# A change to a kernel

A Trainium2 kernel in raw Bass. Each change is traced through the code before it is run; then its result is given, and at the end why.

## The inputs

From the reference program:

~~~python
D_MODEL = 1024
BATCH = 1
SEQ = 1024
DEPTH = 2
DEC_BATCH = 1
DEC_SEQ = 32
PAST_LEN = 512
CHUNK = 64
N_MIXERS = 2
N_ATT = (DEPTH + N_MIXERS - 1) // N_MIXERS
N_REC = DEPTH // N_MIXERS
EPS = 1e-6
N_HEADS = 8
ATT_WIDTH = D_MODEL
HEAD_DIM = ATT_WIDTH // N_HEADS
N_KV_HEADS = 2
GROUP = N_HEADS // N_KV_HEADS
KV_WIDTH = N_KV_HEADS * HEAD_DIM
IDX_HEADS = 8
IDX_DIM = 128
MAX_SELECT = 256
QBLK = 128
ROPE_THETA = 10000.0
ATT_SCALE = HEAD_DIM ** -0.5
IDX_SCALE = (IDX_HEADS * IDX_DIM) ** -0.5
ATT_IN = 2 * ATT_WIDTH + 2 * KV_WIDTH + IDX_HEADS * IDX_DIM + IDX_DIM + IDX_HEADS
REC_HEADS = 8
REC_DK = 128
REC_DV = D_MODEL // REC_HEADS
REC_KW = REC_HEADS * REC_DK
REC_WIDTH = REC_HEADS * REC_DV
REC_IN = 2 * REC_KW + 2 * REC_WIDTH
kernel_name = 'dsa_hgrn2_streaming_step'
_drawn_inputs = setup_inputs
def setup_inputs(seed: int = 0) -> dict:
    key = jax.random.key(seed)
    ks = jax.random.split(key, 14)
    nrm = lambda kk, shape, scale: jax.random.normal(kk, shape, jnp.float32) * scale
    return {
        'x_prompt': nrm(ks[0], (BATCH, SEQ, D_MODEL), 1.0),
        'x_sample': nrm(ks[1], (DEC_BATCH, DEC_SEQ, D_MODEL), 1.0),
        'cache_k': nrm(ks[2], (N_ATT, DEC_BATCH, PAST_LEN, N_KV_HEADS, HEAD_DIM), 1.0),
        'cache_v': nrm(ks[3], (N_ATT, DEC_BATCH, PAST_LEN, N_KV_HEADS, HEAD_DIM), 1.0),
        'cache_kidx': nrm(ks[4], (N_ATT, DEC_BATCH, PAST_LEN, IDX_DIM), 1.0),
        'state_rec': nrm(ks[5], (N_REC, DEC_BATCH, REC_HEADS, REC_DK, REC_DV), 0.3),
        'norm_w': 1.0 + nrm(ks[6], (DEPTH, D_MODEL), 0.02),
        'final_norm_w': 1.0 + nrm(ks[7], (D_MODEL,), 0.02),
        'att_w_in': nrm(ks[8], (N_ATT, D_MODEL, ATT_IN), D_MODEL ** -0.5),
        'att_w_out': nrm(ks[9], (N_ATT, ATT_WIDTH, D_MODEL), ATT_WIDTH ** -0.5),
        'rec_w_in': nrm(ks[10], (N_REC, D_MODEL, REC_IN), D_MODEL ** -0.5),
        'rec_w_out': nrm(ks[11], (N_REC, REC_WIDTH, D_MODEL), REC_WIDTH ** -0.5),
        'rec_gnorm_w': 1.0 + nrm(ks[12], (N_REC, REC_HEADS, REC_DV), 0.02),
        'rec_lb_logits': nrm(ks[13], (N_REC, REC_KW), 0.5),
    }
def setup_inputs(seed=0):
    import zlib
    import numpy as np
    out = dict(_drawn_inputs(seed))
    spreads = {}
    factors = {'state_rec': 7.621, 'final_norm_w': 2.863, 'rec_gnorm_w': 5.538}
    for name, (base, spread) in spreads.items():
        noise = np.random.default_rng([zlib.crc32(name.encode()), seed]).standard_normal(out[name].shape)
        drawn = base * np.exp(spread * noise) if base else spread * noise
        out[name] = __import__('jax').numpy.asarray(drawn.astype(out[name].dtype))
    for name, factor in factors.items():
        out[name] = (out[name] * factor).astype(out[name].dtype)
    return out
~~~

## The kernel

This version passes the check below. Parts that the changes do not touch are left out, as marked.

~~~python
from contextlib import ExitStack
import numpy as np
import concourse.bass as bass
from concourse import mybir
ALU = mybir.AluOpType
ACT = mybir.ActivationFunctionType
AX = mybir.AxisListType
F32 = mybir.dt.float32
F32R = mybir.dt.float32r
BF16 = mybir.dt.bfloat16
U32 = mybir.dt.uint32
U8 = mybir.dt.uint8
P = 128
D = 1024
KT = D // P
SEQ, DEC, PAST = 1024, 32, 512
T = SEQ + DEC
NT = (T + P - 1) // P
SAMPLE = NT - 1
CW = T // 3
EPS = 1e-6
# ... lines 22 to 38 left out
REC_TILES = [(_part, _head) for _head in range(RH) for _part in (REC_F, REC_Q, REC_V, REC_Z)]
# ... lines 40 to 42 left out
def rows(t):
    return DEC if t == SAMPLE else P
def span(t):
    return slice(t * P, t * P + rows(t))
# ... lines 47 to 57 left out
def build(nc, io):
    with ExitStack() as ctx:
        def sem(name):
            return ctx.enter_context(nc.semaphore(name))
        ps = [ctx.enter_context(nc.psum_tensor(f"bank{i}", [P, 512], F32)) for i in range(4)]
        wide = ctx.enter_context(nc.psum_tensor("wide", [P, 4, 512], F32))
# ... lines 64 to 66 left out
        half = space("minus_half", [P, 1])
        stats = space("stats", [P, 3, NT])
        hi_at, lo_at, third_at = (space.at + i * BIG for i in range(3))
        rest_at = space.at + 3 * BIG
        S = dict(io=io, sem=sem, ps=ps, wide=wide, ident=ident, columns=columns, half=half, stats=stats,
# ... lines 72 to 84 left out
        S["q_dram"] = nc.dram_tensor("q_rotated", (HEADS, HD, T), F32, kind="Internal").ap()
        S["h_dram"] = nc.dram_tensor("residual", (T, D), F32, kind="Internal").ap()
        S["g_dram"] = nc.dram_tensor("gated", (RH, DV, T), F32, kind="Internal").ap()
# ... lines 88 to 125 left out
def split_normed(dve, S, layer, bank, g, t, tr_ready, count, hi_done, lo_done, act_hi_done=None):
    r = rows(t)
    dve.wait_ge(tr_ready, count)
    x = bank.rearrange("p (k q) -> p k q", k=4)[:, :, 0:r]
    w = S["columns"][:, layer, 4 * g:4 * g + 4]
    hi = S["hn_hi"][:, 4 * g:4 * g + 4, span(t)]
    if act_hi_done:
        dve.wait_ge(act_hi_done, t + 1)
    else:
        own = count if layer else t + 1
        dve.tensor_tensor(hi, x, w.unsqueeze(2).to_broadcast([P, 4, r]), ALU.mult).then_inc(hi_done, 1)
        dve.wait_ge(hi_done, own)
    for k in range(4):
        last = dve.scalar_tensor_tensor(S["hn_lo"][:, 4 * g + k, span(t)], x[:, k], w[:, k:k + 1],
                                        hi[:, k].bitcast(F32), ALU.mult, ALU.subtract)
    last.then_inc(lo_done, 1)
# ... lines 142 to 145 left out
        last = pe.matmul(out, l, r, start=n == 0, stop=n == len(passes) - 1)
    return last
def out_weights_hi(act, S, c):
    (ks, cols), n = weight_pieces()[c], c // 2
    act.copy(S["wo_hi"][n][:, ks, :], S["wo_raw"][:, ks, cols]).then_inc(S["wo_hi_done"], 1)
# ... lines 151 to 155 left out
def split_weights_hi(act, S, c):
    slot = c % W_SLOTS
    act.wait_ge(S["raw_in"][slot], 16 * (c // W_SLOTS + 1))
    act.copy(S["w_hi"][:, slot], S["w_raw"][:, slot]).then_inc(S["w_hi_done"], 1)
def split_weights_lo(pool, S, c):
    slot = c % W_SLOTS
# ... lines 162 to 173 stand in the diff
                             start=k == 0 and (x, y) == kinds[0], stop=k == KT - 1 and (x, y) == kinds[-1])
# ... lines 175 to 182 stand in the diff
    pool.wait_ge(pool_order, t + 1)
    pool.tensor_tensor(stats[0:r, 2, t:t + 1], stats[0:r, 1, t:t + 1], half[0:r, :],
                       ALU.pow).then_inc(rstd_ready, 1)
def token_rows(io, t):
    if t == SAMPLE:
        return io["x_sample"][0]
    return io["x_prompt"][0, span(t), :]
def cached_keys(score):
    return score[:, 0:PAST // P * 384].rearrange("p (b c) -> p b c", b=PAST // P)
def layers(nc, S, space):
    swapped = space("swapped", [P, 3, CW])
# ... lines 194 to 196 left out
    S["signs"] = space("signs", [P, D], BF16)
# ... lines 198 to 221 left out
def input_norm(nc, S):
    io, sem, ps, wide = S["io"], S["sem"], S["ps"], S["wide"]
    stats, half, ident, columns = S["stats"], S["half"], S["ident"], S["columns"]
    ident_in, rows_in, norm_in = sem("ident_in"), sem("rows_in"), sem("norm_in")
    x_in, wv_in = [sem(f"x_in{i}") for i in range(3)], [sem(f"wv_in{i}") for i in range(2)]
    half_ready, squares_ready, mean_ready, rstd_ready = sem("half_ready"), sem("sq0"), sem("mean0"), sem("rstd0")
    columns_ready, columns_out = sem("columns_ready"), sem("columns_out")
    xn_ready, tr_ready, hi_done, lo_done = sem("xn_ready"), sem("tr_ready"), sem("hn_hi0"), sem("hn_lo0")
# ... lines 230 to 235 left out
    xin = space("xin", [P, 3, D])
    xn = space("xn", [P, 2, D])
    wv_raw, wv_lo, wv_hi = S["wv_raw"], S["wv_lo"], space("wv_hi", [P, KT, VW], F32R)
    junk = S["relu"][:].rearrange("p s c -> p (s c)")
    norm_w = S["swapped"][:].rearrange("p s c -> p (s c)")[:, 0:D]
    KV = KVH * HD
    def sync(sp):
        for t in range(NT):
            if t >= 3:
                sp.wait_ge(xn_ready, t - 2)
                sp.wait_ge(squares_ready, t - 2)
            sp.dma_start(xin[0:rows(t), t % 3, :], token_rows(io, t)).then_inc(x_in[t % 3], 16)
# ... lines 248 to 269 left out
    def scalar(act):
        def upper(t):
            for g in range(2):
                act.wait_ge(tr_ready, 2 * t + g + 1)
                act.copy(S["hn_hi"][:, 4 * g:4 * g + 4, span(t)], transposed(t, g)).then_inc(hi_done, 1)
        def value_weights(g):
            ks = slice(4 * g, 4 * g + 4)
            act.wait_ge(wv_in[g], 32)
            act.copy(wv_hi[:, ks, :], wv_raw[:, ks, :]).then_inc(wv_hi_done, 1)
        def read_v(t):
            act.wait_ge(v_ready, t + 1)
            src = wide[token_block(t)[1], 2 + t % 2, :]
            act.copy(S["v"][0:rows(t), t, :], src[:, 0:KV])
            act.mul(S["wi"][0:rows(t), t, :], src[:, KV:VW], IDX_SCALE).then_inc(v_read, 1)
        for t in range(NT):
            r = rows(t)
            act.wait_ge(x_in[t % 3], 16 * (t // 3 + 1))
            if t:
                act.wait_ge(squares_ready, t)
            act.activation(junk[0:r], xin[0:r, t % 3, :], ACT.Square,
                           accum_out=stats[0:r, 0, t:t + 1]).then_inc(squares_ready, 1)
# ... lines 291 to 299 left out
                split_weights_hi(act, S, t - FIRST_WEIGHT - 2)
        upper(NT - 1)
        for t in range(NT - 3, NT):
            read_v(t)
    def gpsimd(pool):
# ... lines 305 to 311 stand in the diff
        def scale(t):
            r = rows(t)
            dve.wait_ge(rstd_ready, t + 1)
            if t >= 2:
                dve.wait_ge(tr_ready, 2 * (t - 1))
            dve.scalar_tensor_tensor(xn[0:r, t % 2, :], xin[0:r, t % 3, :], stats[0:r, 2, t:t + 1],
                                     norm_w[0:r], ALU.mult, ALU.mult).then_inc(xn_ready, 1)
        def lower(t):
            for g in range(2):
                dve.wait_ge(hi_done, 2 * t + g + 1)
                at = slice(4 * g, 4 * g + 4)
                dve.tensor_tensor(S["hn_lo"][:, at, span(t)], transposed(t, g),
                                  S["hn_hi"][:, at, span(t)].bitcast(F32), ALU.subtract).then_inc(lo_done, 1)
        def value_weights(g):
            ks = slice(4 * g, 4 * g + 4)
# ... lines 327 to 335 left out
        for t in range(1, NT):
# ... lines 337 to 339 left out
            if t == 4:
                dve.wait_ge(columns_ready, 1)
                dve.tensor_copy(columns[:].rearrange("p l k -> p (l k)"), wide[:, 0, 0:4 * KT]).then_inc(columns_out, 1)
    def tensor(pe):
        def values(t, g):
            pe.wait_ge(lo_done, 2 * t + g + 1)
            pe.wait_ge(wv_lo_done, g + 1)
            for k in range(4 * g, 4 * g + 4):
                for x, w in ((S["hn_hi"], wv_hi), (S["hn_hi"], wv_lo), (S["hn_lo"], wv_hi)):
                    last = pe.matmul(wide[:, 2 + t % 2, 0:VW], x[:, k, token_block(t)[0]], w[:, k, :],
# ... lines 350 to 353 left out
        for t in range(NT + 1):
            if t < NT:
                r = rows(t)
                pe.wait_ge(xn_ready, t + 1)
                for g in range(2):
                    if t >= 2:
                        pe.wait_ge(lo_done, 2 * (t - 2) + g + 1)
# ... lines 361 to 364 left out
                    last.then_inc(tr_ready, 1)
            if t == 4:
                pe.wait_ge(rows_in, 48)
                pe.transpose(wide[:, 0, 0:4 * KT], by_row[:], ident[0:4 * KT, 0:4 * KT]).then_inc(columns_ready, 1)
# ... lines 369 to 378 left out
def attention_project(nc, S):
    io, sem, ps, wide, hn = S["io"], S["sem"], S["ps"], S["wide"], (S["hn_hi"], S["hn_lo"])
# ... lines 381 to 403 left out
    N = len(units)
# ... lines 405 to 412 left out
    after = {}
# ... lines 414 to 424 left out
    def rotated(i):
        kind, c, part, target = units[i]
# ... lines 427 to 429 left out
    lo_done, v_read = S["w_lo_done"], S["v_read"]
# ... lines 431 to 436 left out
    k_tr, k_out, stored, open_done = sem("k_tr"), sem("k_out"), [sem("stored0"), sem("stored1")], sem("open_done")
# ... lines 438 to 448 left out
    if True:
        def sync(sp):
# ... lines 451 to 454 left out
            def store_q(c, parts):
                for i, (kind, tile, part, head) in enumerate(units):
                    if kind == "q" and tile == c and part in parts:
                        sp.wait_ge(rope_done, n_rope[i + 1])
                        sp.dma_start(q_dram[head, :, part * CW:(part + 1) * CW],
                                     relu[:, n_q[i] % 2, 0:CW]).then_inc(q_stored[n_q[i] % 2], 16)
            def store_rows(t):
# ... lines 462 to 467 left out
                sp.dma_start(k_dst.rearrange("t h d -> t (h d)"), src[:, 0:256]).then_inc(stored[t % 2], 16)
                sp.dma_start(ki_dst, src[:, 256:384]).then_inc(stored[t % 2], 16)
# ... lines 470 to 537 left out
        def scalar(act):
# ... lines 539 to 548 left out
            def count_signs(step):
                act.wait_ge(proposed, step + 1)
                for i in SIGNED:
                    t = itiles[i]
                    act.activation(signs[0:rows(t), 0:keys(t)], score[0:rows(t), at[t]:at[t] + keys(t)], ACT.Sign,
                                   bias=bits[0:rows(t), (step + 1) % 2, i:i + 1].bitcast(F32), scale=-1.0,
                                   accum_out=counts[0:rows(t), i:i + 1]).then_inc(act_counted, 1)
# ... lines 556 to 631 left out
        def vector(dve):
# ... lines 633 to 658 left out
            def turn():
                link(dve.tensor_tensor(flat(0), counts[:, NI:2 * NI], limits[:, 0, :], ALU.is_ge))
                step(dve.tensor_scalar(flat(1), flat(0), 2.0, -1.0, ALU.mult, ALU.add))
                link(dve.tensor_tensor(flat(2), flat(0), limits[:, 2, :], ALU.mult))
                link(dve.tensor_tensor(flat(2), flat(2), limits[:, 1, :], ALU.add))
                for i, t in enumerate(itiles):
                    step(dve.tensor_scalar(sel[:, 3, i:i + 1], flat(2)[:, i:i + 1], -2.0 if i in SIGNED else -1.0,
                                           keys(t) + 1.0, ALU.mult, ALU.add))
                for i, t in enumerate(itiles):
                    r = rows(t)
                    step(dve.tensor_scalar(tile(i, t), tile(i, t), sel[0:r, 1, i:i + 1], None, ALU.mult))
                dve.wait_ge(order, n_order)
                for t in itiles:
                    close(t)
                dve.wait_ge(order, n_order)
            def count(i, t, bound, op, first):
                r = rows(t)
                dve.wait_ge(order, n_order - (i > 0))
                step(dve.tensor_scalar(marks[0:r, i % 2, 0:keys(t)], tile(i, t), bound, 0.0, op, ALU.add,
                                       accum_out=counts[0:r, first + i:first + i + 1]))
# ... lines 679 to 743 left out
def attention(nc, S):
    sem, ps, wide, pT, q_dram = S["sem"], S["ps"], S["wide"], S["pT"], S["q_dram"]
    gT, kT, v, ident = S["gT"], S["kT"], S["v"], S["ident"]
    kTs, cv, score, opened = S["kTs"], S["cv"], S["score"], S["open"]
    items = [(t, h) for t in range(NT) for h in range(HEADS)]
    N, LAG, RING = len(items), 4, 5
# ... lines 750 to 769 left out
    low = space("low", [P, 3, N])
# ... lines 771 to 780 left out
    if True:
# ... lines 782 to 868 left out
        def vector(dve):
# ... lines 870 to 875 left out
            def marking(t):
# ... lines 877 to 884 left out
                return [
                    start,
                    lambda: link(dve.tensor_scalar(above, x, bound, 0.0, ALU.is_gt, ALU.add,
                                                   accum_out=counts[0:r, i:i + 1])),
# ... lines 889 to 895 left out
            def shift(i):
# ... lines 897 to 901 left out
                dve.tensor_tensor_reduce(out=probs[0:r, i % RING, 0:n], in0=logits[0:r, i % 2, 0:n],
                                         in1=masks[t], scale=-ATT_SCALE, scalar=3.0e38, op0=ALU.add,
                                         op1=ALU.min, accum_out=low[0:r, 0, i:i + 1]).then_inc(logits_read, 1)
            def gate(g):
                t, h = items[4 * g]
                dve.wait_ge(mixed, g + 1)
                dve.tensor_tensor(gT[:, h:h + 4, span(t)],
                                  ps[2 + g % 2][:, 0:4 * rows(t)].rearrange("p (g q) -> p g q", g=4),
                                  gT[:, h:h + 4, span(t)], ALU.mult).then_inc(gated, 1)
# ... lines 911 to 913 left out
            for i in range(N + 12):
# ... lines 915 to 921 left out
                if 2 <= i <= N + 1:
                    t, h = items[i - 2]
                    dve.wait_ge(exp_done, i - 1)
                    dve.reciprocal(low[0:rows(t), 2, i - 2:i - 1], low[0:rows(t), 1, i - 2:i - 1]).then_inc(inv_done, 1)
# ... lines 926 to 933 left out
        def scalar(act):
            for i in range(N + LAG):
                if i < N:
# ... lines 937 to 939 left out
                    act.activation(probs[0:r, i % RING, 0:n], probs[0:r, i % RING, 0:n], ACT.Exp, scale=-1.0,
                                   bias=low[0:r, 0, i:i + 1], accum_out=low[0:r, 1, i:i + 1]).then_inc(exp_done, 1)
# ... lines 942 to 962 left out
def attention_out(nc, S):
    io, sem, ps, wide = S["io"], S["sem"], S["ps"], S["wide"]
    stats, half, gT, ident = S["stats"], S["half"], S["gT"], S["ident"]
    w_lo_done, x_in = S["wo_lo_done"], [sem("x2_in0"), sem("x2_in1")]
    g_hi_done, g_lo_done, shifted = sem("g_hi_done"), sem("g_lo_done"), sem("sample_rows")
    added = sem("sample_added")
    out_ready, h_ready, squares_ready = sem("out_ready"), sem("h_ready"), sem("sq1")
    mean_ready, rstd_ready, hn_scaled = sem("mean1"), sem("rstd1"), sem("hn_scaled")
    tr_ready, hi_done, lo_done, stored = sem("tr1"), sem("hn_hi1"), sem("hn_lo1"), [sem("h_stored0"), sem("h_stored1")]
    space = Space(nc, S["rest_at"])
    w_hi, w_lo = S["wo_hi"], [S["wo_lo"][:, :, n * 512:(n + 1) * 512] for n in range(2)]
    xin = Space(nc, S["marks_at"])("x_again", [P, 2, D])
    below = Space(nc, S["rest_at"] + KT * 512 * 4)
    h = below("h_rows", [P, 2, D])
    junk = below("junk1", [P, D])
    rows_s = junk[0:DEC, :]
    below.at = S["score_at"]
    g_hi = below("g_hi", [P, 2, KT, P], F32R)
    g_lo = below("g_lo", [P, 2, KT, P], F32R)
    hn = below("hn_rows", [P, D])
    assert below.at <= S["wo_at"]
    if True:
        def sync(sp):
            for t in range(NT):
                if t >= 2:
# ... lines 988 to 1003 stand in the diff
                pe.wait_ge(g_lo_done, t + 1)
                pe.wait_ge(w_lo_done, 2)
            last = output_product(pe, S, (g_hi, g_lo), (w_hi, w_lo), t, 0,
                                  range(2 * quarter, min(2 * quarter + 2, KT - t)))
            if step == 3:
                last.then_inc(out_ready, 1)
        def tensor(pe):
            for t in range(NT):
                pe.wait_ge(g_lo_done, t + 1)
                for n in range(2):
                    u = 2 * t + n
                    if u == 0:
                        continue
                    if u >= 4:
                        pe.wait_ge(h_ready, u - 3)
                    if u == 1:
                        pe.wait_ge(w_lo_done, 4)
                    output_product(pe, S, (g_hi, g_lo), (w_hi, w_lo), t, n,
                                   range(KT - 1 if u == 2 else 0, KT)).then_inc(out_ready, 1)
# ... lines 1023 to 1029 stand in the diff
                    pe.wait_ge(lo_done, 2 * (t - 1) + g + 1)
                for k in range(4):
                    kk = 4 * g + k
                    last = pe.transpose(wide[:, g, k * P:k * P + r], hn[0:r, kk * P:kk * P + P], ident[0:r, 0:r])
# ... lines 1034 to 1052 stand in the diff
                if t >= 2:
                    dve.wait_ge(stored[t % 2], 16 * (t // 2))
                    dve.wait_ge(squares_ready, t - 1)
# ... lines 1056 to 1062 stand in the diff
                        product_rows = rows_s[:, of]
                    dve.tensor_tensor(h[0:r, t % 2, of], product_rows, xin[0:r, t % 2, of], ALU.add).then_inc(h_ready, 1)
                dve.wait_ge(h_ready, 2 * t + 2)
                dve.wait_ge(rstd_ready, t + 1)
                if t:
                    dve.wait_ge(tr_ready, 2 * t)
                dve.tensor_scalar(hn[0:r, :], h[0:r, t % 2, :], stats[0:r, 2, t:t + 1], None,
                                  ALU.mult).then_inc(hn_scaled, 1)
                if t:
                    transposed(t - 1)
# ... lines 1073 to 1084 stand in the diff
                        act.wait_ge(out_ready, u + 1)
                        act.copy(rows_s[:, n * 512:(n + 1) * 512], ps[u % 4][DEC:2 * DEC, :]).then_inc(shifted, 1)
                act.wait_ge(h_ready, 2 * t + 2)
                if t:
                    act.wait_ge(squares_ready, t)
                act.activation(junk[0:r], h[0:r, t % 2, :], ACT.Square,
# ... lines 1091 to 1102 stand in the diff
    part, head = REC_TILES[c]
    return io["rec_w_in"][0].rearrange("(k p) (part c) -> part p k c", p=P, part=4)[part, :, :, head * P:(head + 1) * P]
def rec_weights_hi(act, S, c):
    slot = c % REC_SLOTS
    act.wait_ge(S["rec_raw_in"][slot], 16 * (c // REC_SLOTS + 1))
    act.copy(S["rw_hi"][:, slot], S["rw_raw"][:, slot]).then_inc(S["rec_hi_done"], 1)
# ... lines 1109 to 1113 left out
def recurrence(nc, S):
    io, sem, ps, wide, hn = S["io"], S["sem"], S["ps"], S["wide"], (S["hn_hi"], S["hn_lo"])
    g_dram, ident, columns, half = S["g_dram"], S["ident"], S["columns"], S["half"]
# ... lines 1117 to 1122 left out
    def pair_groups(level):
        return (0, 1, 2) if P >> level <= DEC else (0, 1)
    def seconds(x, level):
        return x.rearrange("... (n s m) -> ... n s m", s=2, m=P >> (level + 1))
    for p in range(RH):
# ... lines 1128 to 1136 left out
        for level in [LEVELS] + list(range(LEVELS)):
# ... lines 1138 to 1151 left out
    raw_in, lo_done = S["rec_raw_in"], S["rec_lo_done"]
    g_stored, g_in, wf_hi_done = sem("g_stored"), [sem(f"g_in{t}") for t in range(NT)], sem("wf_hi")
    wf_lo_pool, wf_lo_dve = sem("wf_lo_pool"), sem("wf_lo_dve")
    f_hi_done, f_lo_done, final_ready = sem("f_hi_done"), sem("f_lo_done"), sem("final_ready")
# ... lines 1156 to 1172 left out
    gT = space("g_head", [P, T])
# ... lines 1174 to 1187 left out
    states = space("states", [P, SAMPLE - 1, DV])
# ... lines 1189 to 1201 left out
    f_hi = [Space(nc, at)(f"f_hi{x}", [P, KT, P], F32R) for x, at in enumerate(f_at)]
    f_lo = [Space(nc, at + KT * P * 4)(f"f_lo{x}", [P, KT, P], F32R) for x, at in enumerate(f_at)]
    EARLY = RH - 1
    def f_count(t, late):
        return t + 3 if t >= 2 else 3 + t if late else t + 1
    def f_heads(t, late):
        return slice(0, RH) if t >= 2 else slice(EARLY, RH) if late else slice(0, EARLY)
# ... lines 1209 to 1230 stand in the diff
                                 start=k == 0 and x is f_hi and y == 0, stop=k == RH - 1 and y == 1)
        return last
    S.update(final_hi=final_hi, final_lo=final_lo, final_product=final_product, final_ready=final_ready, EARLY=EARLY,
             products_done=(product_ready, at["out", RH - 1, 2, None] + 1))
    def level_view(x, m):
        n = SEQ if m >= DEC else T
# ... lines 1237 to 1246 left out
    if True:
        def sync(sp):
# ... lines 1249 to 1260 left out
            def load_gated(t):
                sp.dma_start(S["gT"][:, 0:STORED, span(t)],
                             g_dram[0:STORED, :, span(t)].rearrange("h p t -> p h t")).then_inc(g_in[t], 16)
            sp.wait_ge(acc_ready, RH * PER_HEAD)
            load_weights(0)
            load_weights(1)
            sp.wait_ge(g_stored, 16 * STORED)
            load_gated(0)
            load_gated(1)
# ... lines 1270 to 1276 stand in the diff
                if i >= 4:
                    pe.wait_ge(acc_read, i - 3)
# ... lines 1279 to 1285 stand in the diff
                               [lambda n, x=x: x[:, n, part * CW:(part + 1) * CW] for x in hn])
                last.then_inc(acc_ready, 1)
            def multiply(kind, head, g, level=None):
                i = at[kind, head, g, level]
                if i >= 4:
# ... lines 1291 to 1296 left out
                for j, c in enumerate(range(cs.start, cs.stop)):
                    out = wide[0:r, i % 4, j * P:(j + 1) * P]
                    at_c = slice(c * P, c * P + r)
# ... lines 1300 to 1307 left out
                    elif kind == "state":
                        if j == 0:
                            pe.wait_ge(act_read, n_act[max(at["k_T", head, g, None], at["v_T", head, g, None]) + 1])
                        last = pe.matmul(wide[:, i % 4, j * P:(j + 1) * P], kbT[0:r, c, :], v[0:r, slot, c, :],
# ... lines 1312 to 1328 left out
                            last = pe.matmul(out, qb[:, at_c], state, start=False, stop=True)
                    else:
                        if j == 0 and g == 0:
                            pe.wait_ge(out_done, 2 * (head + 1))
                        last = pe.transpose(wide[:, i % 4, j * P:j * P + r], o[0:r, c, :], ident[0:r, 0:r])
# ... lines 1334 to 1340 stand in the diff
                for j in range(3, 9):
                    project(u + j)
                project(u + 9)
                for g in range(3):
                    multiply("v_T", p, g)
# ... lines 1346 to 1359 left out
                for level in [LEVELS] + list(range(LEVELS)):
# ... lines 1361 to 1365 left out
            for t in range(2):
                final_product(pe, t, 0, slice(0, EARLY))
            for g in range(3):
                multiply("out_T", RH - 1, g)
        def scalar(act):
            def read_projection(i):
                head, j = divmod(i, PER_HEAD)
                slot, (part, third) = head % 2, divmod(j, 3)
                function = (ACT.Sigmoid, ACT.Silu, ACT.Copy, ACT.Silu)[part]
                dst = (k[:, slot], q[:, slot], vT, zT[:, slot])[part]
                act.wait_ge(acc_ready, i + 1)
                act.activation(dst[:, third * CW:(third + 1) * CW], ps[(i + 2) % 4][:, 0:CW], function).then_inc(acc_read, 1)
            def read_product(kind, head, g, dst):
# ... lines 1379 to 1383 left out
                act.copy(dst[0:r, cs, :], src).then_inc(act_read, 1)
# ... lines 1385 to 1406 left out
            def final_weights_hi(c):
                ks, cols = weight_pieces()[c]
                act.wait_ge(wf_in[c], 16)
                act.copy(S["wf_hi"][:, ks, cols], S["wf_raw"][:, ks, cols]).then_inc(wf_hi_done, 1)
# ... lines 1411 to 1453 left out
        def gpsimd(pool):
# ... lines 1455 to 1457 left out
            def keep(head):
                pool.wait_ge(g_ready, head + 1)
                pool.tensor_scalar(k[:, head % 2, :], k[:, head % 2, :], -1.0, 1.0, ALU.mult, ALU.add).then_inc(k_ready, 1)
            def store_gated(head):
                pool.wait_ge(dve_read, n_dve[at["out_T", head, 2, None] + 1])
                pool.dma_start(g_dram[head], gT[:]).then_inc(g_stored, 16)
            keep(0)
            split(SLOTS)
            for head in range(RH):
# ... lines 1467 to 1474 left out
                pool.tensor_tensor(kb[:], kb[:], k[:, slot, :], ALU.mult).then_inc(k_scaled, 1)
                for level in range(LEVELS):
# ... lines 1477 to 1481 left out
                    pool.tensor_tensor(x, x, level_view(k[:, slot], m)[:, :, 0, :],
                                       ALU.mult).then_inc(k_scaled, 1)
# ... lines 1484 to 1486 left out
                pool.tensor_tensor(x, x, level_view(levels[:, LEVELS], 1)[:, :, 0, :],
                                   ALU.mult).then_inc(k_scaled, 1)
# ... lines 1489 to 1497 left out
                for c in range(2):
                    cs, r = ((slice(0, SAMPLE), P), (slice(SAMPLE, NT), DEC))[c]
                    pool.wait_ge(act_read, n_act[at["out", head, 1 + c, None] + 1])
                    pool.tensor_tensor(squares[0:r, cs], o[0:r, cs], o[0:r, cs], ALU.mult).then_inc(squares_done, 1)
                pool.wait_ge(sums_done, 2 * head + 2)
                pool.tensor_scalar(sums[:, 1, :], sums[:, 0, :], 1.0 / DV, EPS, ALU.mult, ALU.add).then_inc(mean_done, 1)
                pool.wait_ge(mean_done, head + 1)
                pool.tensor_tensor(sums[:, 2, :], sums[:, 1, :], half[:].to_broadcast([P, NT]),
                                   ALU.pow).then_inc(rstd_done, 1)
# ... lines 1507 to 1510 left out
            for stored in state_stored:
                pool.wait_ge(stored, 32 * (RH // 2))
        def vector(dve):
# ... lines 1514 to 1531 left out
            def gate_out(head):
                if head >= STORED:
                    dve.wait_ge(acc_ready, RH * PER_HEAD)
                for g in range(3):
# ... lines 1536 to 1540 left out
                    dve.scalar_tensor_tensor(gT[:, tokens] if head < STORED else S["gT"][:, head, tokens],
                                             wide[:, i % 4, 0:(cs.stop - cs.start) * r], columns[:, 3, head:head + 1],
                                             zT[:, head % 2, tokens], ALU.mult, ALU.mult).then_inc(dve_read, 1)
            def differences(head):
# ... lines 1545 to 1550 left out
                dve.tensor_tensor_scan(b[:, 0:T], reset[:], logs[:], 0.0, ALU.mult, ALU.add).then_inc(diff_ready, 1)
# ... lines 1552 to 1570 left out
            def scale_queries(head):
# ... lines 1572 to 1575 left out
                dve.tensor_tensor(qb[:], qb[:], q[:, slot, :], ALU.mult).then_inc(q_scaled, 1)
                for level in range(LEVELS):
# ... lines 1578 to 1580 left out
                    dve.tensor_tensor(x, x, level_view(q[:, slot], m)[:, :, 1, :], ALU.mult).then_inc(q_scaled, 1)
# ... lines 1582 to 1584 left out
                dve.tensor_tensor(x, x, level_view(levels[:, LEVELS], 1)[:, :, 1, :], ALU.mult).then_inc(q_scaled, 1)
            def forget(head):
                dve.wait_ge(acc_read, head * PER_HEAD + 3)
                dve.tensor_scalar(k[:, head % 2, :], k[:, head % 2, :], bound[:, 5, head:head + 1], bound[:, 4, head:head + 1], ALU.mult,
                                  ALU.add).then_inc(f_ready, 1)
                dve.wait_ge(f_ready, head + 1)
                dve.tensor_scalar(logs[:], k[:, head % 2, :], G_FLOOR, 1.0, ALU.max, ALU.min).then_inc(g_ready, 1)
            def carry(head):
# ... lines 1593 to 1595 left out
                for g in range(3):
# ... lines 1597 to 1599 left out
                    for j, c in enumerate(range(cs.start, cs.stop)):
                        part = wide[:, i % 4, j * P:(j + 1) * P]
# ... lines 1602 to 1616 left out
            def select_pairs(head):
                for g in range(3):
# ... lines 1619 to 1621 left out
                    part = wide[0:r, i % 4, :].rearrange("p (c x) -> p c x", x=P)[:, 0:n, 0:r]
                    dve.wait_ge(product_ready, i + 1)
                    dve.tensor_tensor(pairs[0:r, cs, 0:r], part, twos[0:r, 0:r].unsqueeze(1).to_broadcast([r, n, r]),
                                      ALU.mult).then_inc(dve_read, 1)
                before = {g: at["pairs", head, g, LEVELS] for g in range(3)}
                for level in range(LEVELS):
                    for g in pair_groups(level):
# ... lines 1629 to 1634 left out
                        part = wide[0:r, i % 4, :].rearrange("p (c x) -> p c x", x=P)[:, 0:n, 0:r]
                        part = seconds(part, level)[:, :, :, 1, :]
                        dve.wait_ge(product_ready, i + 1)
                        dve.wait_ge(dve_read, n_dve[before[g] + 1])
                        dve.copy_predicated(dst, mask.unsqueeze(1).to_broadcast([r, n, blocks, m]), part).then_inc(dve_read, 1)
                        before[g] = i
            sets = ((slice(0, SAMPLE), P), (slice(SAMPLE, NT), DEC))
            def norm_sums(head):
                for c, (cs, r) in enumerate(sets):
                    dve.wait_ge(squares_done, 2 * head + c + 1)
                    dve.tensor_reduce(sums[0:r, 0, cs], squares[0:r, cs], AX.X, ALU.add).then_inc(sums_done, 1)
            def norm(head):
                dve.wait_ge(rstd_done, head + 1)
                for c, (cs, r) in enumerate(sets):
                    n = cs.stop - cs.start
                    x = o[0:r, cs]
                    dve.tensor_tensor(x, x, sums[0:r, 2, cs].unsqueeze(2).to_broadcast([r, n, DV]),
                                      ALU.mult).then_inc(out_done, 1)
# ... lines 1653 to 1669 left out
            for t in range(2):
                final_lo(dve, t, True)
    return dict(sync=sync, tensor=tensor, scalar=scalar, gpsimd=gpsimd, vector=vector)
def final_out(nc, S):
    io, sem, ps = S["io"], S["sem"], S["ps"]
    stats, half = S["stats"], S["half"]
# ... lines 1676 to 1681 stand in the diff
    fw = space("final_w", [P, D])
    h = space("h_again", [P, 2, D])
    y = space("y", [P, 2, D])
    junk = space("junk2", [P, D])
    def sync(sp):
        S["wait_h_stored"](sp)
        sp.wait_ge(*S["products_done"])
        sp.dma_start(fw[:], io["final_norm_w"].partition_broadcast(P)).then_inc(fw_in, 16)
        for t in range(NT):
# ... lines 1691 to 1703 stand in the diff
            for n in range(2):
                u = 2 * t + n
                if u >= 4:
                    pe.wait_ge(h_ready, u - 3)
# ... lines 1708 to 1714 stand in the diff
            for n in range(2):
# ... lines 1716 to 1753 stand in the diff
INPUTS = ["x_prompt", "x_sample", "cache_k", "cache_v", "cache_kidx", "state_rec", "norm_w", "final_norm_w",
          "att_w_in", "att_w_out", "rec_w_in", "rec_w_out", "rec_gnorm_w", "rec_lb_logits"]
OUTPUTS = [("y_prompt", (1, SEQ, D)), ("y_sample", (1, DEC, D)), ("k_prompt", (1, 1, SEQ, KVH, HD)),
           ("v_prompt", (1, 1, SEQ, KVH, HD)), ("kidx_prompt", (1, 1, SEQ, 128)),
           ("state_rec_prompt", (1, 1, RH, DK, DV)), ("k_sample", (1, 1, DEC, KVH, HD)),
           ("v_sample", (1, 1, DEC, KVH, HD)), ("kidx_sample", (1, 1, DEC, 128)),
           ("state_rec_sample", (1, 1, RH, DK, DV))]
def shape_constants():
    pos = np.concatenate([np.arange(SEQ), PAST + np.arange(DEC)]).astype(np.float32)
# ... lines 1763 to 1766 left out
    for i, t in enumerate(range(2, NT)):
        for p in range(P):
            n = KEYS_S if t == SAMPLE else BLK * ((t * P + p) // BLK + 1)
            k = SEL_SAMPLE if t == SAMPLE else SEL_PROMPT
# ... lines 1771 to 1779 left out
def kernel(**inputs):
# ... lines 1781 to 1783 left out
    arrays, io = {}, {}
    given = {name: np.ascontiguousarray(inputs[name]) for name in INPUTS}
    given.update(shape_constants())
    for name, a in given.items():
        arrays[f"in_{name}"] = a
        io[name] = nc.dram_tensor(f"in_{name}", a.shape, mybir.dt.from_np(a.dtype), kind="ExternalInput").ap()
    for name, shape in OUTPUTS:
        io[name] = nc.dram_tensor(f"out_{name}", shape, F32, kind="ExternalOutput").ap()
# ... lines 1792 to 1794 left out
~~~

## The check

Each version is built for the chip and then run in the instruction-level simulator with its race detector on. The run must end, and the outputs must be finite and agree with the reference within bounds. A version can fail by a data race, a semaphore race, a deadlock, NaN or inf, wrong values, a read of memory that it has not written, or a refusal by the build. The simulator fills memory that was never written with NaN and refuses most reads of bytes that still belong to an earlier tile.

## Change 1, to the kernel above

~~~diff
--- before.py
+++ after.py
@@ -162,12 +162,13 @@
     pool.wait_ge(S["w_hi_done"], c + 1)
     pool.tensor_tensor(S["w_lo"][:, slot], S["w_raw"][:, slot], S["w_hi"][:, slot].bitcast(F32),
                        ALU.subtract).then_inc(S["w_lo_done"], 1)
+OUT_ORDER = [0, 1, 2, SAMPLE] + list(range(3, SAMPLE))
 def token_block(t):
     return (slice(T - P, T), slice(P - DEC, P)) if t == SAMPLE else (span(t), slice(0, P))
 def weight_pieces():
     return [(slice(4 * g, 4 * g + 4), slice(512 * n, 512 * (n + 1))) for n in range(2) for g in range(2)]
 def output_product(pe, S, g_parts, w_parts, t, n, chunks):
-    kinds = ((0, 0), (0, 1)) if t == SAMPLE else ((0, 0), (0, 1), (1, 0))
+    kinds = ((0, 0), (0, 1)) if OUT_ORDER[t] == SAMPLE else ((0, 0), (0, 1), (1, 0))
     for k in chunks:
         for x, y in kinds:
             last = pe.matmul(out_bank(S, t, n), g_parts[x][:, t % 2, k, :], w_parts[y][n][:, k, :],
@@ -175,8 +176,7 @@
     return last
 def out_bank(S, t, n):
     return S["wide"][:, 2 + t, :] if t < 2 and n == 0 else S["ps"][(2 * t + n) % 4][:]
-def norm_stats_pool(pool, stats, half, t, squares_ready, count, pool_order, rstd_ready):
-    r = rows(t)
+def norm_stats_pool(pool, stats, half, t, squares_ready, count, pool_order, rstd_ready, r):
     pool.wait_ge(squares_ready, count)
     pool.tensor_scalar(stats[0:r, 1, t:t + 1], stats[0:r, 0, t:t + 1], 1.0 / D, EPS, ALU.mult,
                        ALU.add).then_inc(pool_order, 1)
@@ -305,7 +305,7 @@
         pool.memset(half[:], -0.5).then_inc(half_ready, 1)
         pool.wait_ge(half_ready, 1)
         for t in range(NT):
-            norm_stats_pool(pool, stats, half, t, squares_ready, t + 1, mean_ready, rstd_ready)
+            norm_stats_pool(pool, stats, half, t, squares_ready, t + 1, mean_ready, rstd_ready, rows(t))
             if 0 <= t - FIRST_WEIGHT - 2 < W_SLOTS:
                 split_weights_lo(pool, S, t - FIRST_WEIGHT - 2)
     def vector(dve):
@@ -988,16 +988,18 @@
                     sp.wait_ge(h_ready, 2 * (t - 1))
                 if t == 0:
                     sp.wait_ge(*S["marks_read"])
-                sp.dma_start(xin[0:rows(t), t % 2, :], token_rows(io, t)).then_inc(x_in[t % 2], 16)
-                if t == SAMPLE:
+                sp.dma_start(xin[0:rows(OUT_ORDER[t]), t % 2, :], token_rows(io, OUT_ORDER[t])).then_inc(x_in[t % 2], 16)
+                if t == NT - 1:
                     sp.wait_ge(g_lo_done, NT)
                     for c in range(REC_SLOTS):
                         sp.dma_start(S["rw_raw"][:, c], rec_weights(io, c)).then_inc(S["rec_raw_in"][c], 16)
                 if t >= 1:
                     sp.wait_ge(h_ready, 2 * t)
-                    sp.dma_start(S["h_dram"][span(t - 1), :], h[0:rows(t - 1), (t - 1) % 2, :]).then_inc(stored[(t - 1) % 2], 16)
+                    store_h(sp, t - 1)
             sp.wait_ge(h_ready, 2 * NT)
-            sp.dma_start(S["h_dram"][span(SAMPLE), :], h[0:DEC, SAMPLE % 2, :]).then_inc(stored[SAMPLE % 2], 16)
+            store_h(sp, NT - 1)
+        def store_h(sp, t):
+            sp.dma_start(S["h_dram"][span(OUT_ORDER[t]), :], h[0:rows(OUT_ORDER[t]), t % 2, :]).then_inc(stored[t % 2], 16)
         def early_out(pe, step):
             t, quarter = divmod(step, 4)
             if quarter == 0:
@@ -1023,7 +1025,7 @@
                 if t >= 1:
                     turn(pe, t - 1)
         def turn(pe, t):
-            r = rows(t)
+            r = rows(OUT_ORDER[t])
             pe.wait_ge(hn_scaled, t + 1)
             for g in range(2):
                 if t >= 1:
@@ -1034,19 +1036,19 @@
                 last.then_inc(tr_ready, 1)
         def split_gated_lo(dve, t):
             dve.wait_ge(g_hi_done, t + 1)
-            low = g_hi[:, t % 2, :, DEC:2 * DEC] if t == SAMPLE else g_lo[:, t % 2]
-            dve.tensor_tensor(low, gT[:, :, span(t)], g_hi[:, t % 2, :, 0:rows(t)].bitcast(F32),
+            low = g_hi[:, t % 2, :, DEC:2 * DEC] if OUT_ORDER[t] == SAMPLE else g_lo[:, t % 2]
+            dve.tensor_tensor(low, gT[:, :, span(OUT_ORDER[t])], g_hi[:, t % 2, :, 0:rows(OUT_ORDER[t])].bitcast(F32),
                               ALU.subtract).then_inc(g_lo_done, 1)
         def split_gated_hi(act, t):
             if t >= 2:
                 act.wait_ge(out_ready, 2 * (t - 1))
-            act.copy(g_hi[:, t % 2, :, 0:rows(t)], gT[:, :, span(t)]).then_inc(g_hi_done, 1)
+            act.copy(g_hi[:, t % 2, :, 0:rows(OUT_ORDER[t])], gT[:, :, span(OUT_ORDER[t])]).then_inc(g_hi_done, 1)
         def vector(dve):
             def transposed(t):
                 for g in range(2):
-                    split_normed(dve, S, 1, wide[:, g, :], g, t, tr_ready, 2 * t + g + 1, hi_done, lo_done)
+                    split_normed(dve, S, 1, wide[:, g, :], g, OUT_ORDER[t], tr_ready, 2 * t + g + 1, hi_done, lo_done)
             for t in range(NT):
-                r = rows(t)
+                r = rows(OUT_ORDER[t])
                 if 2 <= t + 1 < NT:
                     split_gated_lo(dve, t + 1)
                 dve.wait_ge(x_in[t % 2], 16 * (t // 2 + 1))
@@ -1056,7 +1058,7 @@
                 for n in range(2):
                     of, product_rows = slice(n * 512, (n + 1) * 512), out_bank(S, t, n)[0:r, :]
                     dve.wait_ge(out_ready, 2 * t + n + 1)
-                    if t == SAMPLE:
+                    if OUT_ORDER[t] == SAMPLE:
                         dve.tensor_tensor(xin[0:r, t % 2, of], product_rows, xin[0:r, t % 2, of], ALU.add).then_inc(added, 1)
                         dve.wait_ge(added, n + 1)
                         dve.wait_ge(shifted, n + 1)
@@ -1073,12 +1075,13 @@
             transposed(NT - 1)
         def scalar(act):
             for t in range(NT):
-                r = rows(t)
+                r = rows(OUT_ORDER[t])
                 if 2 <= t + 1 < NT:
                     split_gated_hi(act, t + 1)
-                if t == SAMPLE:
+                if t == NT - 1:
                     for c in range(REC_SLOTS):
                         rec_weights_hi(act, S, c)
+                if OUT_ORDER[t] == SAMPLE:
                     act.wait_ge(squares_ready, t)
                     for n in range(2):
                         u = 2 * t + n
@@ -1091,12 +1094,12 @@
                                accum_out=stats[0:r, 0, t:t + 1]).then_inc(squares_ready, 1)
         def gpsimd(pool):
             for t in range(NT):
-                if t == SAMPLE:
+                if t == NT - 1:
                     for c in range(REC_SLOTS):
                         rec_weights_lo(pool, S, c)
-                norm_stats_pool(pool, stats, half, t, squares_ready, t + 1, mean_ready, rstd_ready)
+                norm_stats_pool(pool, stats, half, t, squares_ready, t + 1, mean_ready, rstd_ready, rows(OUT_ORDER[t]))
     S["early_out"], S["split_gated_hi"], S["split_gated_lo"] = early_out, split_gated_hi, split_gated_lo
-    S["turn_sample"], S["hn_lo1"], S["out_read"], S["sample_read"] = lambda pe: turn(pe, SAMPLE), lo_done, h_ready, shifted
+    S["turn_last"], S["hn_lo1"], S["out_read"], S["sample_read"] = lambda pe: turn(pe, NT - 1), lo_done, h_ready, shifted
     S["h_stored"], S["out_done"] = stored, out_ready
     return dict(sync=sync, tensor=tensor, scalar=scalar, gpsimd=gpsimd, vector=vector)
 def rec_weights(io, c):
@@ -1209,22 +1212,24 @@
     def final_hi(act, t, late):
         of = f_heads(t, late)
         act.wait_ge(dve_read, n_dve[at["out_T", RH - 1 if late else RH - 2, 2, None] + 1])
-        act.wait_ge(g_in[t], 16)
+        tile = OUT_ORDER[t]
+        act.wait_ge(g_in[tile], 16)
         if t >= 2:
             act.wait_ge(final_ready, 2 * (t - 1))
-        act.copy(f_hi[t % 2][:, of, 0:rows(t)], S["gT"][:, of, span(t)]).then_inc(f_hi_done, 1)
+        act.copy(f_hi[t % 2][:, of, 0:rows(tile)], S["gT"][:, of, span(tile)]).then_inc(f_hi_done, 1)
     def final_lo(dve, t, late):
         of = f_heads(t, late)
         dve.wait_ge(f_hi_done, f_count(t, late))
-        low = f_hi[t % 2][:, of, DEC:2 * DEC] if t == SAMPLE else f_lo[t % 2][:, of]
-        dve.tensor_tensor(low, S["gT"][:, of, span(t)], f_hi[t % 2][:, of, 0:rows(t)].bitcast(F32),
+        tile = OUT_ORDER[t]
+        low = f_hi[t % 2][:, of, DEC:2 * DEC] if tile == SAMPLE else f_lo[t % 2][:, of]
+        dve.tensor_tensor(low, S["gT"][:, of, span(tile)], f_hi[t % 2][:, of, 0:rows(tile)].bitcast(F32),
                           ALU.subtract).then_inc(f_lo_done, 1)
     def final_product(pe, t, n, heads):
         w_n = [x[:, :, n * 512:(n + 1) * 512] for x in (S["wf_hi"], S["wf_lo"])]
         if (t, n) in ((0, 0), (0, 1)):
             pe.wait_ge(wf_lo_dve if n else wf_lo_pool, 2)
         pe.wait_ge(f_lo_done, f_count(t, heads.stop == RH))
-        kinds = ((f_hi, 0), (f_hi, 1)) if t == SAMPLE else ((f_hi, 0), (f_lo, 0), (f_hi, 1))
+        kinds = ((f_hi, 0), (f_hi, 1)) if OUT_ORDER[t] == SAMPLE else ((f_hi, 0), (f_lo, 0), (f_hi, 1))
         for k in range(heads.start, heads.stop):
             for x, y in kinds:
                 last = pe.matmul(ps[(2 * t + n) % 4][:], x[t % 2][:, k, :], w_n[y][:, k, :],
@@ -1270,7 +1275,7 @@
             load_weights(2)
             load_weights(3)
             for t in range(2, NT):
-                load_gated(t)
+                load_gated(OUT_ORDER[t])
         def tensor(pe):
             def project(i):
                 c, part = divmod(i, 3)
@@ -1279,7 +1284,7 @@
                 else:
                     pe.wait_ge(S["out_read"], 2 * SAMPLE - 1 + i)
                 if i < 3:
-                    pe.wait_ge(S["hn_lo1"], 2 * (((part + 1) * CW + P - 1) // P))
+                    pe.wait_ge(S["hn_lo1"], (6, 14, 2 * NT)[part])
                 if part == 0:
                     pe.wait_ge(lo_done, c + 1)
                 last = product(pe, ps[(i + 2) % 4][:, 0:CW], [lambda n, x=x: x[:, c % SLOTS, n, :] for x in w],
@@ -1334,7 +1339,7 @@
                 last.then_inc(product_ready, 1)
             project(0)
             project(1)
-            S["turn_sample"](pe)
+            S["turn_last"](pe)
             project(2)
             for p in range(RH):
                 u = p * PER_HEAD
@@ -1676,6 +1681,7 @@
     final_hi, final_lo, final_product, out_ready = (S[n] for n in ("final_hi", "final_lo", "final_product", "final_ready"))
     fw_in, h_in, shifted = sem("fw_in"), [sem("h_in0"), sem("h_in1")], sem("sample_rows2")
     h_ready, squares_ready, added = sem("h2_ready"), sem("sq2"), sem("sample_added2")
+    last_mean = sem("last_mean")
     mean_ready, rstd_ready, y_ready, stored = sem("mean2"), sem("rstd2"), sem("y_ready"), [sem("y_stored0"), sem("y_stored1")]
     space = Space(nc, S["levels_at"])
     rows_s = space("sample_rows_f", [DEC, D])
@@ -1691,13 +1697,17 @@
             if t >= 2:
                 sp.wait_ge(y_ready, t - 1)
                 sp.wait_ge(squares_ready, t - 1)
-            sp.dma_start(h[0:rows(t), t % 2, :], S["h_dram"][span(t), :]).then_inc(h_in[t % 2], 16)
+            tile = OUT_ORDER[t]
+            sp.dma_start(h[0:rows(tile), t % 2, :], S["h_dram"][span(tile), :]).then_inc(h_in[t % 2], 16)
             if t >= 1:
                 sp.wait_ge(y_ready, t)
-                sp.dma_start(y_rows(io, t - 1), y[0:rows(t - 1), (t - 1) % 2, :]).then_inc(stored[(t - 1) % 2], 16)
-        sp.wait_ge(y_ready, NT)
-        sp.dma_start(y_rows(io, SAMPLE), y[0:DEC, SAMPLE % 2, :]).then_inc(stored[SAMPLE % 2], 16)
-        sp.wait_ge(stored[0], 16 * ((NT + 1) // 2))
+                last = OUT_ORDER[t - 1]
+                sp.dma_start(y_rows(io, last), y[0:rows(last), (t - 1) % 2, :]).then_inc(stored[(t - 1) % 2], 16)
+        for n in range(2):
+            of = slice(n * 512, (n + 1) * 512)
+            sp.wait_ge(y_ready, NT + n)
+            sp.dma_start(y_rows(io, OUT_ORDER[NT - 1])[:, of], y[:, (NT - 1) % 2, of]).then_inc(stored[(NT - 1) % 2], 16)
+        sp.wait_ge(stored[0], 16 * ((NT + 1) // 2 + 1))
         sp.wait_ge(stored[1], 16 * (NT // 2))
     def tensor(pe):
         for t in range(NT):
@@ -1708,7 +1718,7 @@
                 final_product(pe, t, n, slice(S["EARLY"] if t < 2 and n == 0 else 0, RH)).then_inc(out_ready, 1)
     def vector(dve):
         for t in range(NT):
-            r = rows(t)
+            r = rows(OUT_ORDER[t])
             if 2 <= t + 1 < NT:
                 final_lo(dve, t + 1, True)
             dve.wait_ge(h_in[t % 2], 16 * (t // 2 + 1))
@@ -1716,38 +1726,57 @@
                 product_rows = ps[(2 * t + n) % 4][0:r, :]
                 half_row = h[0:r, t % 2, n * 512:(n + 1) * 512]
                 dve.wait_ge(out_ready, 2 * t + n + 1)
-                if t == SAMPLE:
+                if OUT_ORDER[t] == SAMPLE:
                     dve.tensor_tensor(half_row, product_rows, half_row, ALU.add).then_inc(added, 1)
                     dve.wait_ge(added, n + 1)
                     dve.wait_ge(shifted, n + 1)
                     product_rows = rows_s[:, n * 512:(n + 1) * 512]
                 dve.tensor_tensor(half_row, product_rows, half_row, ALU.add).then_inc(h_ready, 1)
             dve.wait_ge(h_ready, 2 * t + 2)
+            if t == NT - 1:
+                dve.wait_ge(mean_ready, NT)
+                dve.wait_ge(squares_ready, NT + 1)
+                dve.scalar_tensor_tensor(stats[:, 1, t:t + 1], stats[:, 2, t:t + 1], 1.0 / D, stats[:, 1, t:t + 1],
+                                         ALU.mult, ALU.add).then_inc(last_mean, 1)
             dve.wait_ge(rstd_ready, t + 1)
             if t >= 2:
                 dve.wait_ge(stored[t % 2], 16 * (t // 2))
             if t == 0:
                 dve.wait_ge(fw_in, 16)
-            dve.scalar_tensor_tensor(y[0:r, t % 2, :], h[0:r, t % 2, :], stats[0:r, 2, t:t + 1], fw[0:r, :],
-                                     ALU.mult, ALU.mult).then_inc(y_ready, 1)
+            for of in [slice(0, D)] if t < NT - 1 else [slice(0, 512), slice(512, D)]:
+                dve.scalar_tensor_tensor(y[0:r, t % 2, of], h[0:r, t % 2, of], stats[0:r, 2, t:t + 1], fw[0:r, of],
+                                         ALU.mult, ALU.mult).then_inc(y_ready, 1)
     def scalar(act):
         for t in range(NT):
-            r = rows(t)
+            r = rows(OUT_ORDER[t])
             if 2 <= t + 1 < NT:
                 final_hi(act, t + 1, True)
-            if t == SAMPLE:
+            if OUT_ORDER[t] == SAMPLE:
                 for n in range(2):
                     u = 2 * t + n
                     act.wait_ge(out_ready, u + 1)
                     act.copy(rows_s[:, n * 512:(n + 1) * 512], ps[u % 4][DEC:2 * DEC, :]).then_inc(shifted, 1)
+            if t == NT - 1:
+                act.wait_ge(squares_ready, t)
+                for n in range(2):
+                    of = slice(n * 512, (n + 1) * 512)
+                    act.wait_ge(h_ready, 2 * t + n + 1)
+                    act.activation(junk[:, of], h[:, t % 2, of], ACT.Square,
+                                   accum_out=stats[:, 2 * n, t:t + 1]).then_inc(squares_ready, 1)
+                continue
             act.wait_ge(h_ready, 2 * t + 2)
             if t:
                 act.wait_ge(squares_ready, t)
             act.activation(junk[0:r], h[0:r, t % 2, :], ACT.Square,
                            accum_out=stats[0:r, 0, t:t + 1]).then_inc(squares_ready, 1)
     def gpsimd(pool):
-        for t in range(NT):
-            norm_stats_pool(pool, stats, half, t, squares_ready, t + 1, mean_ready, rstd_ready)
+        for t in range(NT - 1):
+            norm_stats_pool(pool, stats, half, t, squares_ready, t + 1, mean_ready, rstd_ready, rows(OUT_ORDER[t]))
+        last = slice(NT - 1, NT)
+        pool.wait_ge(squares_ready, NT)
+        pool.tensor_scalar(stats[:, 1, last], stats[:, 0, last], 1.0 / D, EPS, ALU.mult, ALU.add).then_inc(mean_ready, 1)
+        pool.wait_ge(last_mean, 1)
+        pool.tensor_tensor(stats[:, 2, last], stats[:, 1, last], half[:], ALU.pow).then_inc(rstd_ready, 1)
     return dict(sync=sync, tensor=tensor, scalar=scalar, gpsimd=gpsimd, vector=vector)
 def y_rows(io, t):
     return io["y_sample"][0] if t == SAMPLE else io["y_prompt"][0, span(t), :]
~~~

### Trace

1. Hunks in order.
 - `OUT_ORDER = [0,1,2,8,3,4,5,6,7]` (NT=9, SAMPLE=8); the sample moves from position 8 to position 3. `output_product` chooses `kinds` by tile.
 - `norm_stats_pool` takes `r`; the input_norm call passes `rows(t)`.
 - attention_out sync: `xin` loads, weight prefetch at NT-1, `store_h`.
 - `turn`, `split_gated_lo/hi`, vector, scalar and gpsimd: tiles through OUT_ORDER, slots and semaphores by position; `turn_last` replaces `turn_sample`.
 - recurrence: `final_hi`, `final_lo`, `final_product`, `load_gated`, and the `hn_lo1` waits `(6, 14, 18)`.
 - final_out: tiles by OUT_ORDER; the last position's squares, mean, `y` and store are halved; new semaphore `last_mean`; stored[0] target rises.

2. Does any call of `norm_stats_pool` lack `r`? The input_norm and attention_out calls pass it, and final_out passes it for eight positions. `store_h` is defined after `sync`, but `sync` runs only from the returned dict, so the name is bound.

3. Sample at position 3, attention_out operands. `act.copy(g_hi[:, 1, :, 0:32], gT[:, :, 1024:1056])`, then DVE writes columns 32:64 of the same slot. PE reads all 128 stationary columns of slot 1. Columns 64:128 hold position 1's tile, written there before; result rows 64:128 are not read. `g_lo` slot 1 is skipped at position 3 and rewritten at 5, after `out_ready` 8. No unwritten byte is read.

4. Is gT of tile 8 finished when position 3 reads it? `gate` writes it last of all, on DVE. ACT reaches `split_gated_hi(3)` in its trip t=2. In trip t=1 ACT waited `h_ready` 4, and those increments come from DVE adds behind every attention gate. The Trainium skill's TensorE page describes the VectorE queue as strict FIFO, and the VectorE page says the next op normally starts only after the pipe empties; the passing `split_normed` also signs four writes with the last one's increment. DVE's own reread waits `g_hi_done` 4, which ACT raises after that wait. Closed.

5. PSUM at position 3: u=6 and 7, banks ps[2] and ps[3]. PE waits h_ready 3 and 4. DVE reads partitions 0:32 while ACT reads 32:64. The skill's PSUM page says different quadrants of one bank may be accessed together. Reuse at u=10 waits h_ready 7, given only after `dve.wait_ge(shifted, 1)`. Bank order holds.

6. Could `rows_s`, which is `junk[0:32]`, be overwritten? ACT waits squares_ready 3, copies two halves, then waits h_ready 8 before Square into junk. DVE's h_ready 8 follows its last read of rows_s. At position 4 ACT waits squares_ready 4. Safe in the middle of the loop as well.

7. `xin` and `h` slots. Position 5 loads xin slot 1 after h_ready 8, so the sample's in-place add and its reread are over. Position 5 overwrites h slot 1 after stored[1] 32 and squares_ready 4. Sample storage goes to h_dram rows 1024:1056 from `h[0:32, 1]`. stored[0] gets five increments of 16 and stored[1] four, as before.

8. Stall check in trip 3: ACT issues `split_gated_hi(4)` on out_ready 6, then waits out_ready 7 and 8. PE issues the position-3 products before `turn(2)`, and their h_ready waits were raised by position 1. DVE's `split_gated_lo(4)` needs g_hi_done 5, issued before ACT's shifted copies. No cycle. Trip 8: g_lo_done 9 is issued in DVE trip 7, so the prefetch and ACT's weight copies can proceed.

9. Recurrence waits. Part 0 reads columns 0:352, tiles 0..2, positions 0..2: 6. Part 1 reads 352:704, tiles 2..5; tile 5 is position 6, giving 14. Part 2 reaches tile 8 and tile 7 at position 8: 18. project(1) precedes `turn_last`, and 14 needs only turns 0..6, issued earlier. `out_read` 15+i still matches u=14..17 for banks 2,3,0,1. `split_normed` uses position counts for hi_done and the tile for span and rows.

10. Is newly live storage overlaid? At position 8 g_lo slot 0 and f_lo[0] are now used, where the sample left them alone. The layouts of rw_raw, rw_hi and f_at are in left-out lines, so no overlap can be shown. The prefetch is issued while g_hi slot 0 of that position is still live, as before. This leaves residual risk only.

11. final_hi waits `g_in[tile]`, and `load_gated(OUT_ORDER[t])` raises each tile's semaphore once. f_hi_done counts remain t+3. f_hi[1] columns 64:128 at position 3 were written by both early and late copies at position 1. Matching.

12. Last position of final_out. ACT waits squares_ready 8, then h_ready 17 for `stats[:,0,8]` (squares 9), and h_ready 18 for `stats[:,2,8]` (squares 10). Pool waits 9, writes `stats[:,1,8] = s0/D + EPS`, mean_ready 9. DVE waits mean_ready 9 and squares_ready 10, then forms `s2/D + stats1`, last_mean 1. Pool then writes `stats[:,2,8]`, after DVE has read it. DVE waits rstd_ready 9. EPS enters once, and every exchange has a wait. Nothing circular: h_ready 18 is raised before DVE's waits.

13. Old readers of `stats[:,2,8]`: input_norm's xn scaling and attention_out's hn scaling on DVE, long before h_ready 17 of this phase. All 128 rows are written before use, and `half` is filled on all rows.

14. y counts: eight whole increments, then 9 and 10. Sync stores the halves after 9 and 10, from slot 0. stored[0] receives four earlier stores plus two halves: 96 = 16*((9+1)//2+1). stored[1] gets 64. DVE's wait for 64 on stored[0] at t=8 precedes y_ready 9, so the half stores cannot fill it early. Sample output comes from `y[0:32, 1]` to y_sample.

15. New operands: the scalar_tensor_tensor takes [128,1] SBUF views, in-place on in1 element for element; the Square halves write disjoint junk columns. One semaphore is added; the total cannot be formed from the printed lines.

16. Weighing: the riskiest new access is the early read of gT tile 8 at position 3, closed by ACT's `h_ready` 4 wait behind the gates; the hidden overlays are the remaining doubt. The forecast is that the version passes.

Verdict before the run: it passes the check (chance of passing: 83 in 100).

### Result

The version passed the check. It also gave the right result on a Trainium2 chip.

## Why change 1 passed

A near version read memory that it had not written, or went out of bounds:

~~~text
RuntimeError: Attempt to read data for sbuf tensor stats_52 (id: 9) accessed memory that's partially uninitialized
~~~

From that version to this one:

~~~diff
--- before.py
+++ after.py
@@ -177,6 +177,5 @@
 def out_bank(S, t, n):
     return S["wide"][:, 2 + t, :] if t < 2 and n == 0 else S["ps"][(2 * t + n) % 4][:]
-def norm_stats_pool(pool, stats, half, t, squares_ready, count, pool_order, rstd_ready):
-    r = rows(t)
+def norm_stats_pool(pool, stats, half, t, squares_ready, count, pool_order, rstd_ready, r):
     pool.wait_ge(squares_ready, count)
     pool.tensor_scalar(stats[0:r, 1, t:t + 1], stats[0:r, 0, t:t + 1], 1.0 / D, EPS, ALU.mult,
@@ -307,5 +306,5 @@
         pool.wait_ge(half_ready, 1)
         for t in range(NT):
-            norm_stats_pool(pool, stats, half, t, squares_ready, t + 1, mean_ready, rstd_ready)
+            norm_stats_pool(pool, stats, half, t, squares_ready, t + 1, mean_ready, rstd_ready, rows(t))
             if 0 <= t - FIRST_WEIGHT - 2 < W_SLOTS:
                 split_weights_lo(pool, S, t - FIRST_WEIGHT - 2)
@@ -1099,5 +1098,5 @@
                     for c in range(REC_SLOTS):
                         rec_weights_lo(pool, S, c)
-                norm_stats_pool(pool, stats, half, t, squares_ready, t + 1, mean_ready, rstd_ready)
+                norm_stats_pool(pool, stats, half, t, squares_ready, t + 1, mean_ready, rstd_ready, rows(OUT_ORDER[t]))
     S["early_out"], S["split_gated_hi"], S["split_gated_lo"] = early_out, split_gated_hi, split_gated_lo
     S["turn_last"], S["hn_lo1"], S["out_read"], S["sample_read"] = lambda pe: turn(pe, NT - 1), lo_done, h_ready, shifted
@@ -1773,5 +1772,5 @@
     def gpsimd(pool):
         for t in range(NT - 1):
-            norm_stats_pool(pool, stats, half, t, squares_ready, t + 1, mean_ready, rstd_ready)
+            norm_stats_pool(pool, stats, half, t, squares_ready, t + 1, mean_ready, rstd_ready, rows(OUT_ORDER[t]))
         last = slice(NT - 1, NT)
         pool.wait_ge(squares_ready, NT)
~~~

The likeliest break was a row count taken from the position once positions and tiles differ. `OUT_ORDER` puts tile 7, with 128 rows, at position 8, where `rows(8)` is 32.

In the near version `norm_stats_pool` kept `r = rows(t)`. At position 8 of attention_out, Square filled `stats[0:128, 0, 8]`, but Pool wrote columns 1 and 2 for rows 0 to 31 only. The DVE then scales with `stats[0:r, 2, t:t + 1]` and `r = rows(OUT_ORDER[t])`, which is 128. input_norm had written that column for tile 8's 32 rows only, so rows 32 to 127 had never been written. The message says `stats_52` was "partially uninitialized"; it names no instruction, so this read is the likely one.

The opposite mismatch, position 3 with 32 rows wanted and 128 processed, meets initialised old data from input_norm, and the DVE reads only 32 rows of the result.

`rows(OUT_ORDER[t])` at the attention_out call makes Pool write all 128 rows. The old kernel was safe because position equalled tile. In final_out the last position has its own code on `stats[:, ...]`, with all rows. The rule, no read of unwritten bytes, comes from the check and the message.

The trace in hindsight. The trace reached the pass without testing the line that the near version breaks: step 2 asks only whether a call "lack `r`", not whether its value is the tile's row count, and step 13's "All 128 rows are written before use" speaks of final_out alone. Steps 5, 9, 12 and 14 recount correctly: banks 2 and 3, waits 6, 14 and 18, squares 9 and 10, and 96 on `stored[0]`. Step 4 leans on the phase and gate order in left-out lines, and on the pipe drain, which the Trainium skill's VectorE page says is not a data-visibility fence. Step 10 left the overlay of `rw_raw` and the late `g_lo` open; the passing check settles that for the simulator, and the chip run gave the right result.

To carry over. When a loop is reordered so that position and tile differ, check the value of every row count derived from the index, inside helpers too, and compare the rows written with the rows the next engine reads at the positions where a short and a full tile trade places.
